# A change to a kernel

A Trainium2 kernel in Tile. Each change is traced through the code before it is run; then its result is given, and at the end why.

## The inputs

From the reference program:

~~~python
D_MODEL = 1024
BATCH = 1
SEQ = 2048
DEPTH = 1
DEC_BATCH = 8
DEC_SEQ = 4
PAST_LEN = 16384
PAGE_SIZE = 128
D_MIX = D_MODEL
GLA_WIDTH = D_MIX // 2
GLA_HEADS = 4
GLA_DK = GLA_WIDTH // 2 // GLA_HEADS
GLA_DV = GLA_WIDTH // GLA_HEADS
GLA_RANK = 16
GLA_TAU = 16.0
GLA_CHUNK = 64
SGU_WIDTH = D_MIX - GLA_WIDTH
SGU_HEADS = 4
SGU_DH = SGU_WIDTH // SGU_HEADS
SGU_CHUNK = 128
N_MEM = 256
MEM_HEADS = 4
MEM_DH = D_MODEL // MEM_HEADS
D_FF = 2816
CONV_W = 3
EPS = 1e-6
QK_COLS = GLA_HEADS * GLA_DK
SPLIT_SIZES = (QK_COLS, QK_COLS, GLA_WIDTH, GLA_WIDTH, GLA_RANK, SGU_WIDTH, SGU_WIDTH)
D_IN = 2 * QK_COLS + 2 * GLA_WIDTH + GLA_RANK + 2 * SGU_WIDTH
kernel_name = "hymba_gla_sgu_mem_convffn_step"
_drawn_inputs = setup_inputs
def setup_inputs(seed: int = 0) -> dict:
    key = jax.random.key(seed)
    ks = iter(jax.random.split(key, 40))
    nrm = lambda shape, s=1.0: jax.random.normal(next(ks), shape, jnp.float32) * s
    L = DEPTH
    return {
        "x_prompt": nrm((BATCH, SEQ, D_MODEL)),
        "x_sample": nrm((DEC_BATCH, DEC_SEQ, D_MODEL)),
        "mem_prompt": nrm((BATCH, N_MEM, D_MODEL)),
        "state_gla": nrm((L, DEC_BATCH, GLA_HEADS, GLA_DK, GLA_DV), 0.5),
        "state_conv": nrm((L, DEC_BATCH, CONV_W - 1, D_FF)),
        "cache_mem_k": nrm((L, DEC_BATCH, N_MEM, MEM_HEADS, MEM_DH)),
        "cache_mem_v": nrm((L, DEC_BATCH, N_MEM, MEM_HEADS, MEM_DH)),
        "g_mix": 1.0 + nrm((L, D_MODEL), 0.02),
        "w_in": nrm((L, D_MODEL, D_IN), D_MODEL ** -0.5),
        "w_alpha": nrm((L, GLA_RANK, QK_COLS), GLA_RANK ** -0.5),
        "b_alpha": nrm((L, QK_COLS), 0.02),
        "g_gla_out": 1.0 + nrm((L, GLA_HEADS, GLA_DV), 0.02),
        "g_sgu": 1.0 + nrm((L, SGU_HEADS, SGU_DH), 0.02),
        "w_s": nrm((L, SGU_HEADS, SGU_CHUNK, SGU_CHUNK), 0.5 * SGU_CHUNK ** -0.5),
        "b_s": 1.0 + nrm((L, SGU_HEADS, SGU_CHUNK), 0.02),
        "w_out": nrm((L, D_MIX, D_MODEL), D_MIX ** -0.5),
        "g_x": 1.0 + nrm((L, D_MODEL), 0.02),
        "g_mem": 1.0 + nrm((L, D_MODEL), 0.02),
        "wq_x": nrm((L, D_MODEL, D_MODEL), D_MODEL ** -0.5),
        "wk_x": nrm((L, D_MODEL, D_MODEL), D_MODEL ** -0.5),
        "wv_x": nrm((L, D_MODEL, D_MODEL), D_MODEL ** -0.5),
        "wo_x": nrm((L, D_MODEL, D_MODEL), D_MODEL ** -0.5),
        "g_ffn": 1.0 + nrm((L, D_MODEL), 0.02),
        "w_gate": nrm((L, D_MODEL, D_FF), D_MODEL ** -0.5),
        "w_up": nrm((L, D_MODEL, D_FF), D_MODEL ** -0.5),
        "conv_w": nrm((L, CONV_W, D_FF), CONV_W ** -0.5),
        "conv_b": nrm((L, D_FF), 0.02),
        "w_down": nrm((L, D_FF, D_MODEL), D_FF ** -0.5),
        "g_final": 1.0 + nrm((D_MODEL,), 0.02),
    }
def setup_inputs(seed=0):
    import zlib
    import numpy as np
    out = dict(_drawn_inputs(seed))
    spreads = {}
    factors = {'b_alpha': 6.378,
     'g_gla_out': 6.49,
     'g_sgu': 8.709,
     'b_s': 6.72,
     'g_x': 8.0,
     'g_mem': 2.875,
     'g_ffn': 7.531,
     'conv_b': 17.265,
     'g_final': 20.514}
    for name, (base, spread) in spreads.items():
        noise = np.random.default_rng([zlib.crc32(name.encode()), seed]).standard_normal(out[name].shape)
        drawn = base * np.exp(spread * noise) if base else spread * noise
        out[name] = __import__('jax').numpy.asarray(drawn.astype(out[name].dtype))
    for name, factor in factors.items():
        out[name] = (out[name] * factor).astype(out[name].dtype)
    return out
~~~

## The kernel

This version passes the check below. Parts that the changes do not touch are left out, as marked.

~~~python
from contextlib import ExitStack
from types import SimpleNamespace as NS_
import concourse.bass as bass
import concourse.tile as tile
from concourse import mybir
from concourse.masks import make_identity
from concourse._compat import with_exitstack
F32 = mybir.dt.float32
F32R = mybir.dt.float32r
U8 = mybir.dt.uint8
AF = mybir.ActivationFunctionType
ALU = mybir.AluOpType
# ... lines 13 to 41 left out
):
    nc = tc.nc
    act, dve, pool, pe = nc.scalar, nc.vector, nc.gpsimd, nc.tensor
    cp = ctx.enter_context(tc.tile_pool(name="cp", bufs=1))
    up = ctx.enter_context(tc.tile_pool(name="up", bufs=NU))
    tp_ = ctx.enter_context(tc.tile_pool(name="tp", bufs=NT))
    xp = ctx.enter_context(tc.tile_pool(name="xp", bufs=4))
    wp = ctx.enter_context(tc.tile_pool(name="wp", bufs=NW))
    npool = ctx.enter_context(tc.tile_pool(name="npool", bufs=8))
    dp = ctx.enter_context(tc.tile_pool(name="dp", bufs=1, space=DRAM))
    accp = ctx.enter_context(tc.tile_pool(name="accp", bufs=4, space=PSUM))
# ... lines 53 to 55 left out
    def T_(name, dt=F32):
        return tp_.tile([128, TM], dt, tag="T", name=name)
    def X(name, dt=F32):
        return xp.tile([128, 512], dt, tag="X", name=name)
    def acc(name):
        return accp.tile([128, 512], F32, tag="acc", name=name)
# ... lines 62 to 65 left out
    def const(shape, name, dt=F32):
        return cp.tile(shape, dt, tag=name, name=name)
    def split(hi, lo, src, lo_eng=None):
        act.activation(hi, src, AF.Copy)
        (lo_eng or dve).tensor_tensor(lo, src, hi.bitcast(F32), ALU.subtract)
# ... lines 71 to 79 left out
        pe.matmul(ps, wh, xl, start=False, stop=False)
        pe.matmul(ps, wl, xh, start=False, stop=last)
        return out
    def wraw(name):
        return wp.tile([128, 2 * TM], F32, tag="wraw", name=f"r_{name}", bufs=NRAW)
    def wload(w, k0, nk, m0, mw, name):
        raw = wraw(name)
        r3 = raw[:, :nk * mw].rearrange("p (k m) -> p k m", k=nk)
        nc.sync.dma_start(r3, w[k0 * 128:(k0 + nk) * 128, m0:m0 + mw].rearrange("(k p) m -> p k m", p=128))
        return r3
    def wsplit(raw, name, lo_eng=None):
        sh = list(raw.shape)
        hi = wp.tile(sh, F32R, tag="whi", name=f"h_{name}")
        lo = wp.tile(sh, F32R, tag="wlo", name=f"l_{name}")
        split(hi, lo, raw, lo_eng)
# ... lines 95 to 99 left out
    def wready(src, name):
        def load():
            out = []
            for x, tag in enumerate(("whi", "wlo")):
# ... lines 104 to 108 left out
    def wkeep(dst, *spec):
        def load():
            out = wunit(*spec)
            for x, t in enumerate(out):
# ... lines 113 to 120 left out
            t = wp.tile([128, 2, 4, 128], F32R, tag=("whi", "wlo")[w7n[0] % 2], name=name)
# ... lines 122 to 125 left out
    def seven_make(raw, hi, lo, plain, sums, u, name):
# ... lines 127 to 135 left out
        for x, t in enumerate((hi, lo)):
# ... lines 137 to 140 left out
        for i, t in enumerate((s13, s24)):
# ... lines 142 to 147 left out
            split(sh[:, :512], sl[:, :512], t[:, :512])
            for x, o in enumerate((sh, sl)):
                nc.sync.dma_start(d[:, :, x, ks], v(o[:, :512].bitcast(F32)))
    def seven_tokens(a, b, H, name, apart=False):
        B11, B12, B21, B22 = a[:, :H], a[:, H:2 * H], b[:, :H], b[:, H:2 * H]
        t13, t24 = T_(f"t13{name}"), T_(f"t24{name}")
        lo_, hi_ = slice(0, H), slice(H, 2 * H)
        one = U(f"w1{name}", F32R)
        split(one[:, lo_], one[:, hi_], B11)
# ... lines 157 to 159 left out
        if apart:
            split(th[:, lo_], tl[:, lo_], t13[:, lo_])
# ... lines 162 to 164 left out
        for nm, src, first, second in (("b", b, "A12", "S4"), ("u", t24, "S2", "A22"), ("t", t13, "S1", "S3")):
# ... lines 166 to 169 left out
            split(h[:, c], l[:, c], src[:, c])
# ... lines 171 to 178 left out
    def seven_step(plain, sums, get_xs, H, use, name, early=False, then=None):
        seq = ("A11", "S1", "A12", "S2", "S3", "S4", "A22") if early else ("A11", "S2", "S1", "S3", "A12", "S4", "A22")
        joint = 2 * H <= 512 and not early
        units, at = [], {}
        for nm in seq:
# ... lines 184 to 192 left out
        def fn(*ws):
# ... lines 194 to 196 left out
            xs = get_xs()
            last = len(xs) - 1
# ... lines 199 to 201 left out
            def prod(nm, k0, k1):
# ... lines 203 to 209 left out
                for k in range(k0, k1):
                    mm3(bank[:, i * H:(i + 1) * H], half(nm, 0, k), half(nm, 1, k), *xs[k][nm], k == 0, k == last)
# ... lines 212 to 251 left out
    def flush(before=None):
# ... lines 253 to 260 left out
    def bcast_tokens(rstd, sample, name):
        ps = mps(f"bcp_{name}")
        rh, rl = (npool.tile([128, 4], F32R, tag="n4", name=f"r{x}_{name}", bufs=4) for x in "hl")
        dve.tensor_copy(rh, rstd[:, :4])
        dve.tensor_tensor(rl, rstd[:, :4], rh.bitcast(F32), ALU.subtract)
        for x, r in enumerate((rh, rl)):
            dg = T_(f"dg_{name}{x}", F32R)
# ... lines 268 to 273 left out
        if sample:
            dg = T_(f"dgs_{name}")
# ... lines 276 to 280 left out
    ident = const([128, 128], "ident")
    make_identity(nc, ident)
    ones_r = const([128, 128], "ones", F32R)
    ones = ones_r.bitcast(F32)
    unit = T_("unit")
    pool.memset(unit[:, :128], 1.0)
    pool.tensor_copy(ones_r, unit[:, :128])
    neghalf = const([128, 16], "neghalf")
    pool.memset(neghalf, -0.5)
    junk = const([128, 512], "junk", mybir.dt.bfloat16)
    carry = const([128, FT, 2], "carry")
    sct = const([128, FT, 16], "sct")
# ... lines 293 to 296 left out
    blk = const([NS, NS], "blk")
# ... lines 298 to 301 left out
    blkbc = const([128, 8, NS], "blkbc")
    pool.memset(blkbc, 1.0)
    keep(blkbc, [[-4, 8], [1, NS]], 0, 0)
    keep(blkbc, [[4, 8], [-1, NS]], 3, 0)
    masks = []
    for l in range(7):
        half = 1 << l
        n = 64 // half
        mf = T_(f"mf{l}")
        v = mf[:, :64].rearrange("p (n h) -> p n h", h=half)
        pool.memset(mf[:, :64], 1.0)
        keep(v, [[-2 * half, n], [0, half]], 0, 1)
        keep(v, [[2 * half, n], [0, half]], half - 1, -1)
        m = const([128, 256], f"mask{l}", U8)
        dve.tensor_copy(m.rearrange("p (c i) -> p c i", c=4), mf[:, :64].unsqueeze(1).broadcast_to([128, 4, 64]))
        masks.append(m)
    rep4 = const([NS, 128], "rep4")
    pool.tensor_copy(rep4.rearrange("p (h i) -> p h i", h=4), ident[:NS, :NS].unsqueeze(1).broadcast_to([NS, 4, NS]))
    sum4 = const([128, NS], "sum4")
    dve.tensor_reduce(sum4, ident.rearrange("p (g t) -> p t g", g=4), AX.X, ALU.add)
    sel = const([128, 2], "sel")
    pool.memset(sel, 0.0)
    pool.memset(sel[0:64, 0:1], 1.0)
    pool.memset(sel[64:128, 1:2], 1.0)
    hr = [slice(g * NS, (g + 1) * NS) for g in range(4)]
    sxg = const([128, 8 * NS], "sxg")
    cols_of = {}
    def load_cols(name, *vectors):
        rows = U(f"rows{name}")
        at = {}
        r0 = 0
        for nm, src in vectors:
            n = src.shape[0]
            nc.sync.dma_start(rows[r0:r0 + n, :128], src)
            at[nm] = r0
            r0 += n
        ps = mps(f"colps{name}")
        pe.transpose(ps[:, :r0], rows[:r0, :128], ident[:r0, :r0])
        cols = const([128, r0], f"cols{name}")
        dve.tensor_copy(cols, ps[:, :r0])
        for nm, r in at.items():
            cols_of[nm] = cols[:, r:]
    def gcol(nm, k):
        return cols_of[nm][:, k:k + 1]
    def tiles_of(t):
        return t.rearrange("o (k p) -> (o k) p", p=128)
    def bvec(ap, n, name):
        t = const([128, n], name)
        nc.sync.dma_start(t, ap.partition_broadcast(128))
        return t
    wal = wa = bsb = wsT = wss = None
    def late_constants():
        nonlocal wal, wa, bsb, wsT, wss
        load_cols("b", ("gx", tiles_of(g_x)), ("gffn", tiles_of(g_ffn)),
                  ("cw", conv_w.rearrange("o j (k p) -> (o j k) p", p=128)), ("cb", tiles_of(conv_b)),
                  ("ggla", g_gla_out.rearrange("o h d -> (o h) d")), ("gsgu", g_sgu.rearrange("o h d -> (o h) d")),
                  ("bal", tiles_of(b_alpha)))
        wal = const([128, 256], "wal")
        pool.memset(wal, 0.0)
        for g in range(4):
            nc.sync.dma_start(wal[g * NS:g * NS + 16, :], w_alpha[0])
        war = T_("war")
        war3 = war[:, :128].rearrange("p (k m) -> p k m", m=16)
        nc.sync.dma_start(war3, w_in[0, :, A0:A0 + 16].rearrange("(k p) m -> p k m", p=128))
        wa = const([128, 8, 32], "wa")
        pool.memset(wa, 0.0)
        for k in range(8):
            pool.tensor_scalar(wa[:, k, 0:16], war3[:, k], gcol("gmix", k), None, ALU.mult)
        bsb = bvec(b_s.rearrange("o h i -> (o h i)"), 512, "bsb")
        wsr = T_("wsr")
        nc.sync.dma_start(wsr[:, :512].rearrange("p (h j) -> p h j", h=4), w_s[0].rearrange("h i j -> i h j"))
        wsp = mps("wsp")
        for h in range(4):
            pe.transpose(wsp[:, h * 128:(h + 1) * 128], wsr[:, h * 128:(h + 1) * 128], ident)
        wsT = const([128, 4, 128], "wsT")
        tri = T_("tri")
        pool.memset(tri[:, :128], 1.0)
        pool.affine_select(out=tri[:, :128], in_=tri[:, :128], pattern=[[1, 128]], compare_op=ALU.is_ge, fill=0.0, base=0,
                           channel_multiplier=-1)
        dve.tensor_tensor(wsT, wsp.rearrange("p (h i) -> p h i", h=4),
                          tri[:, :128].unsqueeze(1).broadcast_to([128, 4, 128]), ALU.mult)
        rep = const([4, NS], "rep")
        pool.tensor_copy(rep.rearrange("p (b i) -> p b i", i=4), ident[0:4, 0:4].unsqueeze(1).broadcast_to([4, 8, 4]))
        wss = const([NS, 4, NS], "wss")
        wssp = mps("wssp")
        pe.matmul(wssp[:NS, :16].rearrange("p (h i) -> p h i", h=4), rep, wsT[0:4, :, 0:4], start=True, stop=True)
        for h in range(4):
            dve.tensor_tensor(wss[:, h, :].rearrange("p (b i) -> p b i", i=4), blk3,
                              wssp[:NS, h * 4:(h + 1) * 4].unsqueeze(1).broadcast_to([NS, 8, 4]), ALU.mult)
    def sample_conv():
        scd = state_conv[0].rearrange("b t f -> (b t) f")
        sctp = mps("sctp")
        for j in range(6):
            w = min(512, DFF - j * 512)
            t = T_(f"sc{j}")
            nc.sync.dma_start(t[:16, :w], scd[:, j * 512:j * 512 + w])
            for i in range(w // 128):
                f = j * 4 + i
                pe.transpose(sctp[:, f * 16:(f + 1) * 16], t[:16, i * 128:(i + 1) * 128], ident[:16, :16])
        dve.tensor_copy(sct.rearrange("p f t -> p (f t)"), sctp[:, :FT * 16])
    class Step:
        def __init__(self, fn, units=()):
            self.fn, self.units = fn, list(units)
    def weave(main, *sides):
        out = []
        due = [0.0] * len(sides)
        at = [0] * len(sides)
        for i, m in enumerate(main):
            out.append(m)
            for j, (steps, first, last) in enumerate(sides):
                if i < first:
                    continue
                due[j] = len(steps) * min(1.0, (i - first + 1) / (last - first + 1))
                while at[j] < len(steps) and at[j] < due[j] - 1e-9:
                    out.append(steps[at[j]])
                    at[j] += 1
        for j, (steps, _, _) in enumerate(sides):
            out += steps[at[j]:]
        return out
    def run(steps):
        queue = [(i, u) for i, st in enumerate(steps) for u in st.units]
        cost = lambda u: getattr(u, "cost", 1)
        ready = {}
        made = need = 0
        at = 0
        for i, st in enumerate(steps):
            now[0] = i
            flush(i - 1)
            need += sum(cost(u) for u in st.units)
# ... lines 431 to 441 left out
    for j in range(FT // 2):
        for nm in ("g", "u"):
            plain = dp.tile([128, 3, 2, 4, 128], F32, tag=f"w7{nm}{j}", name=f"w7{nm}{j}")
            sums = dp.tile([128, 4, 2, 4, 128] if nm == "g" else [128, 4, 4, 128], F32, tag=f"s7{nm}{j}", name=f"s7{nm}{j}")
            w7d[nm, j] = plain, sums
    wdd = {}
    for f0, nf in GROUPS:
        for m in range(0, 8, 8 // nf):
            wdd[f0, m] = dp.tile([128, 2, nf, 1024 // nf], F32, tag=f"wd{f0}_{m}", name=f"wd{f0}_{m}")
    mem_st = NS_()
    def mem_load():
        mem = mem_prompt[0]
        mem_st.xt = xt = [[None, None], [None, None]]
        for j in range(2):
            for c in range(2):
                xt[c][j] = t = X(f"mx{c}{j}")
                nc.sync.dma_start(t[:, :512], mem[c * 128:(c + 1) * 128, j * 512:(j + 1) * 512])
    def mem_norm():
        xt, ss = mem_st.xt, narrow("mss")
        mem_st.pair = []
        for k2 in range(4):
            ps = mps(f"mtp{k2}")
            for kk in range(2):
                k = 2 * k2 + kk
                for c in range(2):
                    pe.transpose(ps[:, kk * 256 + c * 128:kk * 256 + (c + 1) * 128],
                                 xt[c][k // 4][:, (k % 4) * 128:(k % 4 + 1) * 128], ident)
            hi, lo = U(f"mh{k2}", F32R), U(f"ml{k2}", F32R)
            for kk in range(2):
                s = slice(kk * 256, (kk + 1) * 256)
                last = split_scaled(hi[:, s], lo[:, s], ps[:, s], gcol("gmem", 2 * k2 + kk))
                mem_st.pair.append((hi[:, s], lo[:, s]))
        for c in range(2):
            for j in range(2):
                behind(last, act.activation(junk, xt[c][j][:, :512], AF.Square,
                                            accum_out=ss[:, 2 * j + c:2 * j + c + 1]))
        dve.tensor_tensor(ss[:, 0:2], ss[:, 0:2], ss[:, 2:4], ALU.add)
        rs = narrow("mrs")
        rstd_of(rs[:, :2], ss[:, :2], 128, 2, 1.0 / D)
        ps = mps("mbc")
        for c in range(2):
            dg = T_(f"mdg{c}")
            dve.tensor_scalar(dg[:, :128], ident, rs[:, c:c + 1], None, ALU.mult)
            pe.matmul(ps[:, c * 128:(c + 1) * 128], ones, dg[:, :128], start=True, stop=True)
        bc = U("mbcs")
        act.activation(bc[:, :256], ps[:, :256], AF.Copy)
        mem_st.rs, mem_st.bc = rs, bc
        mem_st.out, mem_st.t = {}, {}
    def mem_proj(nm, h, od, *ws):
        th, tl, tf = U(f"m{nm}h{h}", F32R), U(f"m{nm}l{h}", F32R), U(f"m{nm}f{h}")
        for dt in range(2):
            ps = acc(f"m{nm}p{h}{dt}")
            ds_ = slice(dt * 128, (dt + 1) * 128)
            for k in range(8):
                wh, wl = ws[k // 4]
                mm3(ps[:, :256], wh[:, k % 4, ds_], wl[:, k % 4, ds_], *mem_st.pair[k], k == 0, k == 7)
            s = slice(dt * 256, (dt + 1) * 256)
            dve.tensor_tensor(tf[:, s], ps[:, :256], mem_st.bc[:, :256], ALU.mult)
            split(th[:, s], tl[:, s], tf[:, s])
        for x, t in enumerate((th, tl)):
            nc.sync.dma_start(kvd[nm, h][:, x], t[:, :512].bitcast(F32))
        if h % 2 == 0:
            mem_st.out[nm] = [U(f"m{nm}o{h}{c}") for c in range(2)]
        for c in range(2):
            ps = mps(f"m{nm}t{h}{c}")
            for d in range(2):
                pe.transpose(ps[:, d * 128:(d + 1) * 128], tf[:, d * 256 + c * 128:d * 256 + (c + 1) * 128], ident)
            dve.tensor_copy(mem_st.out[nm][c][:, (h % 2) * 256:(h % 2 + 1) * 256], ps[:, :256])
            if h % 2:
                nc.sync.dma_start(od[c * 128:(c + 1) * 128, (h - 1) * 256:(h + 1) * 256], mem_st.out[nm][c][:, :512])
    def again(nm, h):
        row = []
        for x in range(2):
            t = X(f"{nm}r{h}{x}", F32R)
            nc.sync.dma_start(t[:, :512].bitcast(F32), kvd[nm, h][:, x])
            row.append(t)
        mem_st.t[nm] = row
    def turn_wq(h, j, raw):
        out = []
        again("k", h)
        for dt in range(2):
            ps = mps(f"wqp{h}{j}{dt}")
            for k in range(4):
                pe.transpose(ps[:, k * 128:(k + 1) * 128], raw[:, k, dt * 128:(dt + 1) * 128], ident)
            hi, lo = U(f"wqh{h}{j}{dt}", F32R), U(f"wql{h}{j}{dt}", F32R)
            split(hi[:, :512], lo[:, :512], ps)
            out.append((hi, lo))
        mem_st.t["w", h, j] = out
    def fold_qk(h, j):
        kh, kl = mem_st.t["k"]
        w = mem_st.t.pop(("w", h, j))
        plain, sums = q7d[h // 2]
        flush()
        for kk in range(2):
            jj = 2 * j + kk
            ps = mps(f"qkp{h}{j}{kk}")
            for k in range(2):
                ks = slice((2 * kk + k) * 128, (2 * kk + k + 1) * 128)
                for dt in range(2):
                    ds_ = slice(dt * 256, (dt + 1) * 256)
                    mm3(ps[:, k * 256:(k + 1) * 256], w[dt][0][:, ks], w[dt][1][:, ks], kh[:, ds_], kl[:, ds_],
                        dt == 0, dt == 1)
            f, hi, lo = U(f"qkf{h}{j}{kk}"), U(f"qkh{h}{j}{kk}", F32R), U(f"qkl{h}{j}{kk}", F32R)
            act.activation(f[:, :512], ps, AF.Copy)
            m0, m1 = slice(0, 256), slice(256, 512)
            if h % 2 == 0:
                mem_st.t["f", jj] = f
                split(hi[:, :512], lo[:, :512], f[:, :512])
                for x, t in enumerate((hi, lo)):
                    put(plain[:, 0:2, x, jj], t[:, :512].bitcast(F32).rearrange("p (s m) -> p s m", s=2))
                continue
            e = mem_st.t.pop(("f", jj))
            split(hi[:, m1], lo[:, m1], f[:, m1])
            for x, t in enumerate((hi, lo)):
                put(plain[:, 2, x, jj], t[:, m1].bitcast(F32))
            t13, t24 = U(f"q13{h}{j}{kk}"), U(f"q24{h}{j}{kk}")
            dve.tensor_tensor(t13[:, m0], f[:, m0], f[:, m1], ALU.add)
            dve.tensor_tensor(t13[:, m1], e[:, m0], f[:, m0], ALU.subtract)
            dve.tensor_tensor(t24[:, m0], t13[:, m0], e[:, m0], ALU.subtract)
            dve.tensor_tensor(t24[:, m1], e[:, m1], t24[:, m0], ALU.subtract)
            for i, t in enumerate((t13, t24)):
                put(sums[:, 2 * i:2 * i + 2, jj], t[:, :512].rearrange("p (s m) -> p s m", s=2))
    def fold_vo(h, jh, wu):
        if jh == 0:
            again("v", h)
        vh, vl = mem_st.t["v"]
        wh, wl = wu
        flush()
        for mt in range(2):
# ... lines 571 to 575 left out
            split(hi[:, :512], lo[:, :512], ps)
            kk = 2 * h + mt
            for x, t in enumerate((hi, lo)):
# ... lines 579 to 581 left out
    for nm, w, od in (("k", wk_x, o_mem_k), ("v", wv_x, o_mem_v)):
        od = od[0, 0].rearrange("m h d -> m (h d)")
        for h in range(4):
            mem_steps.append(Step(lambda a, b, nm=nm, h=h, od=od: mem_proj(nm, h, od, a, b),
                                  [(w[0], 4 * j, 4, h * 256, 256, f"w{nm}{h}{j}") for j in range(2)]))
    qk_steps = []
    for h, j in ((2 * i + hh, j) for i in range(2) for j in range(2) for hh in range(2)):
        qk_steps.append(Step(lambda a, h=h, j=j: turn_wq(h, j, a), [wraw_unit(wq_x[0], 4 * j, 4, h * 256, 256, f"wqf{h}{j}")]))
        qk_steps.append(Step(lambda h=h, j=j: fold_qk(h, j)))
    vo_steps = [Step(lambda a, h=h, jh=jh: fold_vo(h, jh, a), [(wo_x[0], 2 * h, 2, jh * 512, 512, f"wof{h}{jh}")])
# ... lines 592 to 594 left out
    def wmake(w, k0, nk, m0, mw, name, dst, u):
        def load():
            raw = wload(w, k0, nk, m0, mw, name)
# ... lines 598 to 601 left out
    def fm_step(w, m0, get_xs, sample, evac, name, make=None):
        def fn(*ws):
            xs = get_xs()
            for mm in range(2):
                ms = slice(mm * 128, (mm + 1) * 128)
                for ci, (c0, cw) in enumerate(chunks_of(sample)):
                    ps = acc(f"a_{name}{mm}{ci}")
                    for k in range(8):
                        wh, wl = ws[k // 4]
                        mm3(ps[:, :cw], wh[:, k % 4, ms], wl[:, k % 4, ms], xs[k][0][:, c0:c0 + cw],
                            xs[k][1][:, c0:c0 + cw], k == 0, k == 7)
                    evac(mm, ps[:, :cw], c0, cw)
# ... lines 614 to 616 left out
    def tm_steps(w, m0, get_xs, sample, evac, name, apart=None):
        ps = {}
        held = []
        def spread(j):
            if j == 1:
                ps["q"] = mps(f"t_{name}q")
            for k, raw in reversed(held):
                pe.matmul(ps["q"][hr[k % 4]], sxg[:, k * NS:(k + 1) * NS], raw, start=j == 1, stop=j == 3)
            held.clear()
            if j == 3:
                ps["t"] = T_(f"t_{name}t")
                act.activation(ps["t"][:, :512], ps["q"], AF.Copy)
        def fn(j, wu):
            xs = get_xs()
# ... lines 631 to 635 left out
            for c in range(4):
# ... lines 637 to 639 left out
                for kk in range(2):
                    k = 2 * j + kk
                    mm3(ps[c], xs[k][0][:, cs], xs[k][1][:, cs], wh[:, kk], wl[:, kk], k == 0, k == 7)
# ... lines 643 to 659 left out
    def norm_in_steps(B):
# ... lines 661 to 673 left out
        def first():
            B.xss, B.xrs, B.xt = narrow(f"xss{s}"), narrow(f"xrs{s}"), {}
            B.h = [U(f"h{s}_{k}") for k in range(8)]
            B.xs = []
# ... lines 678 to 697 left out
            load(3)
        def smp():
            sp = mps(f"xts{s}")
            for k in range(8):
                pe.transpose(sp[:, k * NS:(k + 1) * NS],
                             B.xt[4][k // 4][:NS, (k % 4) * 128:(k % 4 + 1) * 128], ident[:NS, :NS])
            for k in range(8):
                dve.tensor_copy(B.h[k][:, SB:TM], sp[:, k * NS:(k + 1) * NS])
        def rstd():
            dve.tensor_tensor(B.xss[:, 0:4], B.xss[:, 0:4], B.xss[:, 5:9], ALU.add)
            rstd_of(B.xrs[:, :4], B.xss[:, :4], 128, 4, 1.0 / D)
            if sample:
                dve.tensor_tensor(B.xss[:NS, 4:5], B.xss[:NS, 4:5], B.xss[:NS, 9:10], ALU.add)
                rstd_of(B.xrs[:NS, 4:5], B.xss[:NS, 4:5], NS, 1, 1.0 / D)
        def bcast():
            B.xbc = bcast_tokens(B.xrs, sample, f"x{s}")
        def xn(k):
            hi, lo = U(f"xh{s}_{k}", F32R), U(f"xl{s}_{k}", F32R)
            split_scaled(hi[:, :T], lo[:, :T], B.h[k][:, :T], gcol("gmix", k))
            B.xs.append((hi, lo))
            if sample:
                dve.tensor_scalar(sxg[:, k * NS:(k + 1) * NS], B.h[k][:, SB:TM], gcol("gmix", k), None, ALU.mult)
        out = [first] + [lambda k2=k2: trans(0, k2) for k2 in range(4)] + [second]
        if sample:
            out.append(smp)
        out += [lambda k2=k2: trans(1, k2) for k2 in range(4)]
        out += [lambda k=k: xn(k) for k in range(8)] + [rstd, bcast]
        return [Step(f) for f in out]
    def carry_sample(B, prev):
        def fn():
            for k in range(8):
                pool.tensor_tensor(B.h[k][:, SB:TM], prev.h[k][:, SB:TM], smp.d[:, k * NS:(k + 1) * NS], ALU.add)
        return Step(fn)
    def proj_steps(B):
        s, sample = B.s, B.mix_sample
        T = TM if sample else SB
        nt = 5 if sample else 4
        w = w_in[0]
        xs = lambda: B.xs
        def ev_tm(key, f):
            def evac(ps, c, n):
                if c == 0:
                    B.__dict__[key] = [U(f"{key}{s}{c}") for c in range(nt)]
                f(B.__dict__[key][c][:n, :512], ps, B.xrs[:n, c:c + 1])
            return evac
        def ev_fm(key, i0, f):
            def evac(mm, ps, c0, cw):
                i = i0 + mm
                if c0 == 0:
                    B.__dict__.setdefault(key, {})[i] = U(f"{key}{s}{i}")
                f(B.__dict__[key][i][:, c0:c0 + cw], ps, B.xbc[:, c0:c0 + cw])
            return evac
        scaled = lambda o, i, f: dve.tensor_scalar(o, i, f, None, ALU.mult)
        times = lambda o, i, f: dve.tensor_tensor(o, i, f, ALU.mult)
        def gelu_times(o, i, f):
            dve.tensor_tensor(o, i, f, ALU.mult)
            act.activation(o, o, AF.Gelu_apprx_tanh)
        def a_fn():
            B.aT = T_(f"aT{s}")
            for ci, (c0, cw) in enumerate(chunks_of(sample)):
                ps = mps(f"ap{s}{ci}")
                for k in range(8):
                    pe.matmul(ps[hr[k % 4], :cw], wa[:, k], B.h[k][:, c0:c0 + cw], start=k < 4, stop=k >= 4)
                dve.tensor_tensor(B.aT[:, c0:c0 + cw], ps[:, :cw], B.xbc[:, c0:c0 + cw], ALU.mult)
        out = tm_steps(w, SV0, xs, sample, ev_tm("sv", lambda o, i, f: act.activation(o, i, AF.Gelu_apprx_tanh, scale=f)), f"ws{s}")
        out.append(Step(a_fn))
        out.append(fm_step(w, K0, xs, sample, ev_fm("k", 0, times), f"wk{s}"))
        out.append(fm_step(w, Q0, xs, sample,
                           ev_fm("q", 0, lambda o, i, f: dve.scalar_tensor_tensor(o, i, 0.125, f, ALU.mult, ALU.mult)), f"wq{s}"))
        out += tm_steps(w, V0, xs, sample, ev_tm("v", scaled), f"wv{s}")
        out += [fm_step(w, U0 + h * 128, xs, sample, ev_fm("u", h, gelu_times), f"wu{s}{h}") for h in (0, 2)]
        out += tm_steps(w, R0, xs, sample, ev_tm("r", lambda o, i, f: act.activation(o, i, AF.Silu, scale=f)), f"wr{s}",
                        (lambda: B.last_mix) if sample else None)
        return out
    def norm_of(src, ss, c, n):
        for h in range(4):
            act.activation(junk[:n, :128], src[:n, h * 128:(h + 1) * 128], AF.Square,
                           accum_out=ss[:n, c * 4 + h:c * 4 + h + 1])
    def rstd_of20(rs, ss, sample, inv):
        rstd_of(rs[:, :16], ss[:, :16], 128, 16, inv)
        if sample:
            rstd_of(rs[:NS, 16:20], ss[:NS, 16:20], NS, 4, inv)
    def sgu_steps(B):
        s, sample = B.s, B.mix_sample
        T = TM if sample else SB
        nt = 5 if sample else 4
        def stats():
            B.sss, B.srs = narrow(f"sss{s}", 20), narrow(f"srs{s}", 20)
            for c in range(nt):
                norm_of(B.sv[c], B.sss, c, 128 if c < 4 else NS)
            rstd_of20(B.srs, B.sss, sample, 1.0 / 128)
            B.cat = [None] * 8
        def scale(c):
            n = 128 if c < 4 else NS
            v3 = B.sv[c][:n, :512].rearrange("p (h d) -> p h d", h=4)
            dve.tensor_tensor(v3, v3, B.srs[:n, 4 * c:4 * c + 4].unsqueeze(2).broadcast_to([n, 4, 128]), ALU.mult)
            if c == 4:
                gb, so = T_("gsgub"), T_("svo")
                nc.sync.dma_start(gb[:NS, :512], g_sgu.rearrange("o h d -> (o h d)").partition_broadcast(NS))
                pool.tensor_tensor(so[:NS, :512], B.sv[4][:NS, :512], gb[:NS, :512], ALU.mult)
                nc.sync.dma_start(o_sgu_v[0].rearrange("b t h d -> (b t) (h d)"), so[:NS, :512])
        def mix(h):
            hs_ = slice(h * 128, (h + 1) * 128)
            ps = mps(f"zp{s}{h}")
            for c in range(4):
                B.last_mix = pe.matmul(ps[:, c * 128:(c + 1) * 128], B.sv[c][:, hs_], wsT[:, h, :], start=True, stop=True)
            z = T_(f"z{s}{h}")
            g = gcol("gsgu", h)
            dve.scalar_tensor_tensor(z[:, :SB].rearrange("p (c i) -> p c i", c=4),
                                     ps.rearrange("p (c i) -> p c i", c=4), g,
                                     bsb[:, hs_].unsqueeze(1).broadcast_to([128, 4, 128]), ALU.mult, ALU.add)
            if sample:
                ps = mps(f"zps{s}{h}")
                pe.matmul(ps[:, :NS], B.sv[4][:NS, hs_], wss[:, h, :], start=True, stop=True)
                dve.scalar_tensor_tensor(z[:, SB:TM].rearrange("p (c i) -> p c i", i=4),
                                         ps[:, :NS].rearrange("p (c i) -> p c i", i=4), g,
                                         bsb[:, h * 128:h * 128 + 4].unsqueeze(1).broadcast_to([128, 8, 4]),
                                         ALU.mult, ALU.add)
            pool.tensor_tensor(z[:, :T], z[:, :T], B.u[h][:, :T], ALU.mult)
            hi, lo = U(f"ch{s}{4 + h}", F32R), U(f"cl{s}{4 + h}", F32R)
            split(hi[:, :T], lo[:, :T], z[:, :T], pool)
            B.cat[4 + h] = (hi, lo)
        out = [stats] + [lambda c=c: scale(c) for c in range(nt)] + [lambda h=h: mix(h) for h in range(4)]
        return [Step(f) for f in out]
    state = {0: None, 1: None}
    def gla_steps(B):
# ... lines 824 to 827 left out
        def gates():
# ... lines 829 to 836 left out
            for p in range(2):
                b, t, bias = U(f"b{s}{p}"), T_(f"lgt{s}{p}"), gcol("bal", p)
                for c0, c1 in ((0, SB), (SB, TM))[:2 if sample else 1]:
                    ps = mps(f"lgp{s}{p}{c0}")
                    pe.matmul(ps[:, :c1 - c0], wal[:, p * 128:(p + 1) * 128], B.aT[:, c0:c1], start=True, stop=True)
                    act.activation(t[:, c0:c1], ps[:, :c1 - c0], AF.Abs, bias=bias)
                    dve.tensor_scalar(b[:, c0:c1], ps[:, :c1 - c0], bias, 0.0, ALU.add, ALU.min)
# ... lines 844 to 860 left out
        def diag(p):
            dgp = mps(f"dgp{s}{p}")
            dgs = narrow(f"dgs{s}{p}")
            pr = T_(f"pr{s}{p}")
# ... lines 865 to 878 left out
        def level(p, l):
# ... lines 880 to 886 left out
            e = T_(f"e{s}{p}{l}")
# ... lines 888 to 895 left out
            kr = T_(f"kr{s}{p}{l}")
# ... lines 897 to 924 left out
        def decay(p):
            e0 = T_(f"e0{s}{p}")
# ... lines 927 to 936 left out
            kh = T_(f"kh{s}{p}")
# ... lines 938 to 960 left out
        def states(p):
# ... lines 962 to 968 left out
            t = T_(f"S{s}{p}")
# ... lines 970 to 997 left out
        def smp(p):
            s0 = [s0_of.pop((p, i)) for i in range(2)]
            ps = mps(f"ops{s}{p}")
            for hh in range(2):
# ... lines 1002 to 1004 left out
                qm = T_(f"qm{h}")
                qm3 = qm[:, :256].rearrange("p (b i) -> p b i", b=8)
                pool.tensor_tensor(qm3, blkbc, B.qz[h][:, SB:TM].unsqueeze(1).broadcast_to([128, 8, NS]), ALU.mult)
                for bb in range(8):
                    sl = slice((bb % 4) * 128, (bb % 4 + 1) * 128)
                    pe.matmul(ps[hr[bb % 4], os_], qm3[:, bb], s0[bb // 4][:, sl], start=0 < bb < 4, stop=bb >= 4)
            ot = T_(f"ot{p}")
            dve.tensor_copy(ot[:, :256], ps[:, :256])
            for i in range(2):
                kv = mps(f"kvs{p}{i}")
                so = T_(f"so{p}{i}")
# ... lines 1016 to 1029 left out
        def onorm(c):
# ... lines 1031 to 1033 left out
            t = T_(f"osq{s}{c}")
# ... lines 1035 to 1042 left out
        def back(h):
# ... lines 1044 to 1048 left out
            split_scaled(hi[:, :SB], lo[:, :SB], ps, gcol("ggla", h))
            if sample:
                ps = mps(f"otps{s}{h}")
                pe.transpose(ps[:, :NS], B.o[4][:NS, hs_], ident[:NS, :NS])
                split_scaled(hi[:, SB:TM], lo[:, SB:TM], ps[:, :NS], gcol("ggla", h))
# ... lines 1054 to 1067 left out
    def out_proj_steps(B, unit, src, g, name, sample, first, finished, keep=None, seven=False,
# ... lines 1069 to 1073 left out
        def half(m2, k0, last, begin=True, end=True):
            def fn(wu):
# ... lines 1076 to 1079 left out
                for i in range(2):
                    m = 2 * m2 + i
                    ms = slice(i * 128, (i + 1) * 128)
                    for ci, (c0, cw) in enumerate(chunks_of(sample)):
                        cs = slice(c0, c0 + cw)
                        ps = acc(f"a_{name}{s}{k0}{m}{ci}") if begin else open_.pop(m)
                        for k in range(4):
                            mm = mm3(ps[:, :cw], wh[:, k, ms], wl[:, k, ms], x[k0 + k][0][:, cs], x[k0 + k][1][:, cs],
# ... lines 1088 to 1090 left out
                        if end:
                            dve.tensor_tensor(B.h[m][:, cs], ps[:, :cw], B.h[m][:, cs], ALU.add)
# ... lines 1093 to 1096 left out
            return Step(fn, [unit(k0, m2)])
        def finish(m):
            if seven:
                t = T_(f"{name}g{s}{m}")
                act.activation(t[:, :TH], B.h[m][:, :TH], AF.Copy, scale=gcol(g, m))
# ... lines 1102 to 1105 left out
            else:
                hi, lo = U(f"{name}h{s}{m}", F32R), U(f"{name}l{s}{m}", F32R)
                split_scaled(hi[:, :TH], lo[:, :TH], B.h[m][:, :TH], gcol(g, m))
                B.hn.append((hi, lo))
            if keep:
                dve.tensor_scalar(keep()[:, m * NS:(m + 1) * NS], B.h[m][:, SB:TM], gcol(g, m), None, ALU.mult)
            t = T_(f"{name}q{s}{m}")
# ... lines 1113 to 1138 left out
    def attention_steps(B):
        s, sample = B.s, B.mix_sample
        B.ao = [None] * 8
        B.p = {}
        def scales():
# ... lines 1144 to 1146 left out
            if sample:
                smp.rp, smp.rn = const([128, 1], "srp"), const([128, 1], "srn")
# ... lines 1149 to 1153 left out
        def score(i, nm):
            plain, sums = q7d[i]
            def fn(wu):
# ... lines 1157 to 1167 left out
                if nm == "A11":
                    q[0] = T_(f"p{s}{i}0")
                    act.activation(q[0][:, :512], ps, AF.Copy)
                elif nm == "S2":
                    q[3], q[1] = T_(f"p{s}{i}3"), T_(f"p{s}{i}1")
# ... lines 1173 to 1176 left out
                elif nm == "S3":
                    q[2] = T_(f"p{s}{i}2")
# ... lines 1179 to 1194 left out
        def soften(i, j):
            mx = narrow(f"mx{s}{i}{j}")
            p, c0 = B.p[i][j], 2 * (j % 2)
            dve.tensor_reduce(mx[:, 0:2], p[:, :512].rearrange("p (t m) -> p t m", t=2), AX.X, ALU.max)
            dve.tensor_tensor(mx[:, 0:2], mx[:, 0:2], B.rn[:, c0:c0 + 2], ALU.mult)
            for c in range(2):
                pt = p[:, c * 256:(c + 1) * 256]
                act.activation(pt, pt, AF.Exp, bias=mx[:, c:c + 1], scale=B.rp[:, c0 + c:c0 + c + 1],
# ... lines 1203 to 1207 left out
        def turn(h):
            for mt in range(2):
# ... lines 1210 to 1214 left out
                split(hi[:, :SB], lo[:, :SB], ps)
# ... lines 1216 to 1218 left out
    def sample_steps():
        def of_row(src, bb, name):
            t = T_(name)
# ... lines 1222 to 1226 left out
        def project(w, of, got, name):
            st = {}
            def part(m, j, raw):
                if m % 2 == 0 and j == 0:
                    st["ps"] = mps(f"{name}p{m}")
                for k in range(4):
                    pe.matmul(st["ps"][hr[k], (m % 2) * 256:(m % 2 + 1) * 256], of(4 * j + k), raw[:, k],
                              start=j == 0, stop=j == 1)
                if m % 2 and j:
                    t = T_(f"{name}t{m}")
                    dve.tensor_copy(t[:, :512], st["ps"])
# ... lines 1238 to 1279 left out
        def scores(bb):
# ... lines 1281 to 1283 left out
            for dt in range(2):
                for h in (3, 2, 1, 0):
                    a = (2 * h + dt) * NS
                    pe.matmul(smp.sc[hr[h], :256], qm[:, a:a + NS], cur["kT"][h][:, dt * 256:(dt + 1) * 256],
                              start=bb == 0 and dt == 0, stop=bb == 7 and dt == 1)
        def soft():
            mx = narrow("smx")
            sc = smp.sc
            pt = T_("sp")
# ... lines 1293 to 1304 left out
        def sums(bb):
# ... lines 1306 to 1308 left out
            for mt in range(2):
                for h in (3, 2, 1, 0):
                    a = mt * 128 + h * NS
                    v = cur["v", h // 2][mt]
                    pe.matmul(smp.op[hr[h], :256], pm[:, a:a + NS], v[:, (h % 2) * 256:(h % 2 + 1) * 256],
                              start=bb == 0 and mt == 0, stop=bb == 7 and mt == 1)
        def turned():
            smp.o = U("sos")
            ps = mps("soT")
            t = T_("sot")
# ... lines 1319 to 1331 left out
    def ffn_steps(B, last=False):
# ... lines 1333 to 1338 left out
        def gate_tile(f):
            g = T_(f"g{s}{f}")
# ... lines 1341 to 1346 left out
        def gate_put(eng, f, src, c0, cw):
            g, gs = cur["g", f]
            e = min(c0 + cw, SB)
            eng.tensor_tensor(g[:, 2 + c0:2 + e], src[:, :e - c0], B.fbc[:, c0:e], ALU.mult)
            if c0 + cw > SB:
                eng.tensor_tensor(gs[:, :, 2:6], src[:, SB - c0:cw].rearrange("p (b i) -> p b i", i=4),
                                  B.fbc[:, SB:TM].rearrange("p (b i) -> p b i", i=4), ALU.mult)
        def gate(j):
            def evac(mm, ps, c0, cw):
                f = 2 * j + mm
                if c0 == 0:
                    cur["g", f] = gate_tile(f)
                gate_put(dve, f, ps, c0, cw)
                if c0 + cw >= SB:
# ... lines 1361 to 1377 left out
        def conv(f):
            g, gs3 = cur.pop(("g", f))
            pool.tensor_copy(carry[:, f, :], g[:, SB:SB + 2])
            w0, w1, w2, cb = gcol("cw", f), gcol("cw", FT + f), gcol("cw", 2 * FT + f), gcol("cb", f)
            c = T_(f"c{s}{f}")
# ... lines 1383 to 1394 left out
        def upp(j):
            def evac(mm, ps, c0, cw):
                f = 2 * j + mm
                if c0 == 0:
# ... lines 1399 to 1401 left out
                cs = slice(c0, c0 + cw)
                dve.tensor_tensor(c[:, cs], ps, c[:, cs], ALU.mult)
                split(hi[:, cs], lo[:, cs], c[:, cs])
            return fm_step(w_up[0], j * 256, lambda: B.hn, sample, evac, f"wup{s}{j}", w7d["u", j])
        def upp7(j):
            f = 2 * j
            H = T // 2
            def use(*q):
                for i in range(2):
# ... lines 1411 to 1413 left out
                    split(acts[f + i][0][:, :T], acts[f + i][1][:, :T], c[:, :T])
# ... lines 1415 to 1427 left out
        def last_rows(*ws):
# ... lines 1429 to 1434 left out
            def finish(c, ss):
                for j in range(2):
                    y = cur["free"] if (c, j) == (2, 1) else T_(f"y{s}{c}{j}")
# ... lines 1438 to 1474 left out
        def down(f0, nf, m):
            nm = 8 // nf
            def fn(wu):
                wh, wl = wu
                for mm in range(nm):
                    ms = slice(mm * 128, (mm + 1) * 128)
                    for ci, (c0, cw) in enumerate(chunks_of(sample)):
                        ps = acc(f"d{s}{f0}{m + mm}{ci}")
                        cs = slice(c0, c0 + cw)
                        for k in range(nf):
                            hi, lo = acts[f0 + k]
                            mm3(ps[:, :cw], wh[:, k, ms], wl[:, k, ms], hi[:, cs], lo[:, cs], k == 0, k == nf - 1)
                        dve.tensor_tensor(B.h[m + mm][:, cs], ps[:, :cw], B.h[m + mm][:, cs], ALU.add)
# ... lines 1488 to 1506 left out
    def final_steps(B):
        s, sample = B.s, B.ffn_sample
        gfin = []
        def part(c):
            if c == 0:
                for j in range(2):
                    t = U(f"gf{s}{j}")
                    nc.sync.dma_start(t[:, :512], g_final[j * 512:(j + 1) * 512].partition_broadcast(128))
                    gfin.append(t)
            n = 128 if c < 4 else NS
            dst = y_prompt[0, s * SB + c * 128:s * SB + (c + 1) * 128, :] if c < 4 else \
                y_sample.rearrange("b t d -> (b t) d")
            ss = narrow(f"yss{s}{c}")
            pss = []
            for j in range(2):
                ps = mps(f"yp{s}{c}{j}")
                for i in range(4):
                    pe.transpose(ps[:n, i * 128:(i + 1) * 128], B.h[4 * j + i][:, c * 128:c * 128 + n], ident)
                act.activation(junk[:n], ps[:n], AF.Square, accum_out=ss[:n, j:j + 1])
                pss.append(ps)
            dve.tensor_tensor(ss[:n, 2:3], ss[:n, 0:1], ss[:n, 1:2], ALU.add)
            rstd_of(ss[:n, 3:4], ss[:n, 2:3], n, 1, 1.0 / D)
            for j in range(2):
                y = T_(f"y{s}{c}{j}")
                dve.scalar_tensor_tensor(y[:n, :512], pss[j][:n], ss[:n, 3:4], gfin[j][:n, :512], ALU.mult, ALU.mult)
                nc.sync.dma_start(dst[:, j * 512:(j + 1) * 512], y[:n, :512])
        return [Step(lambda c=c: part(c)) for c in range(5 if sample else 4)]
    def conv_out_steps(src, n, dst, name):
        def part(j):
            nf = min(4, FT - 4 * j)
            ps = mps(f"{name}p{j}")
            for i in range(nf):
                pe.transpose(ps[:n, i * 128:(i + 1) * 128], src[:, 4 * j + i, :], ident)
            t = T_(f"{name}t{j}")
            dve.tensor_copy(t[:n, :nf * 128], ps[:n, :nf * 128])
            nc.sync.dma_start(dst[:, j * 512:j * 512 + nf * 128], t[:n, :nf * 128])
        return [Step(lambda j=j: part(j)) for j in range(6)]
    blocks = []
    for s in range(NSB):
        B = NS_()
        B.s, B.mix_sample, B.ffn_sample = s, s == SAMPLE_MIX, s == SAMPLE_FFN
        blocks.append(B)
    load_cols("a", ("gmem", tiles_of(g_mem)), ("gmix", tiles_of(g_mix)))
    mem_load()
    steps = [Step(mem_norm)]
    norm = norm_in_steps(blocks[0])
    steps += weave(mem_steps, (norm, 0, 11), ([Step(late_constants)], 2, 2))
    after = []
    for s, B in enumerate(blocks):
        proj = proj_steps(B)
        gla, gtail = gla_steps(B)
        nlast = 4 if B.mix_sample else 3
        sgu_st = sgu_steps(B)
        nst = len(sgu_st) - 4
        keep = None
        if B.mix_sample:
            def keep():
                if not hasattr(smp, "x"):
                    smp.x = U("smpx")
                return smp.x
        w1, w2, stat = out_proj_steps(B, lambda k0, m2, s=s: (w_out[0], k0, 4, m2 * 256, 256, f"wo{s}{k0}{m2}"),
                                      lambda B=B: B.cat, "gx", "wo", B.mix_sample, 4, B.mix_sample, keep, seven=True, whole=not B.mix_sample)
        early = [Step(sample_conv)] if B.ffn_sample else []
        folds = [(qk_steps, 0, 10), (vo_steps, 11, 19)] if s == 0 else []
        steps += weave(proj + w1, *folds, (after, 0, 5), (sgu_st[:1], 6, 6), (early, 1, 1), (sgu_st[1:nst], 11, 11), (sgu_st[nst:nst + 2], 12, 13), (sgu_st[nst + 2:], 16, 16), (gla[:1], 4, 4), (gla[1:2], 6, 6), (gla[2:12], 8, 10), (gla[12:-nlast], 10, 13), (gla[-nlast:], 16, 16), (gtail, 16 + B.mix_sample, 18 + B.mix_sample))
        scales, sc, turns = attention_steps(B)
        x1, x2, xstat = out_proj_steps(B, lambda k0, m2, s=s: wready(vod[k0 // 4][:, m2], f"wx{s}{k0}{m2}"),
                                       lambda B=B: B.ao, "gffn", "wx", False, 0, B.ffn_sample, seven=s > 0, whole=True)
        steps += w2 + [stat, scales]
        steps += weave(sc + x1, (turns[:2], 8, 9), (turns[2:3], 13, 13), (turns[3:], 14, 14))
        fstart, fmain, flast = ffn_steps(B, s == NSB - 1)
        B.xstat = xstat.fn
        steps += x2 + ([xstat, fstart] if s == 0 else [])
        sides = []
        if B.mix_sample:
            sides.append((sample_steps(), 1, len(fmain) - 5))
        if s + 1 == NSB:
            ncs = conv_out_steps(carry, 2, o_state_conv[0, 0], "nc")
            sides.append((ncs[:4], 30, 36))
        steps += weave(fmain[:-4], *sides)
        if s + 1 < NSB:
            after = final_steps(B)
            nxt = blocks[s + 1]
            norm = norm_in_steps(nxt)
            if nxt.ffn_sample:
                norm.append(carry_sample(nxt, B))
            steps += weave(fmain[-4:] + flast, (norm, 0, 4))
            if B.ffn_sample:
                after += conv_out_steps(sct, 16, o_state_conv_s[0].rearrange("b t f -> (b t) f"), "ncs")
        else:
            steps += fmain[-4:-2] + flast[:1] + fmain[-2:] + ncs[4:] + flast[1:]
            after = []
    run(steps + after)
_INS = ["x_prompt", "x_sample", "mem_prompt", "state_gla", "state_conv", "cache_mem_k", "cache_mem_v",
        "g_mix", "w_in", "w_alpha", "b_alpha", "g_gla_out", "g_sgu", "w_s", "b_s", "w_out",
        "g_x", "g_mem", "wq_x", "wk_x", "wv_x", "wo_x",
        "g_ffn", "w_gate", "w_up", "conv_w", "conv_b", "w_down", "g_final"]
_OUTS = [(1, 2048, 1024), (8, 4, 1024), (1, 1, 4, 64, 128), (1, 1, 2, 2816), (1, 1, 256, 4, 256),
         (1, 1, 256, 4, 256), (1, 8, 4, 64, 128), (1, 8, 2, 2816), (1, 8, 4, 4, 128)]
def kernel(**inputs):
    import numpy as _np
    import concourse.bacc as _bacc
    import concourse.tile as _tile
    from concourse import mybir as _mybir
    from concourse.bass_utils import run_bass_kernel_spmd as _run
    nc = _bacc.Bacc("TRN2", target_bir_lowering=False, num_devices=1)
    arrays, args = {}, []
    for name in _INS:
        a = _np.ascontiguousarray(inputs[name])
        arrays[f"in_{name}_dram"] = a
        args.append(nc.dram_tensor(f"in_{name}_dram", a.shape, _mybir.dt.from_np(a.dtype), kind="ExternalInput").ap())
    for i, shape in enumerate(_OUTS):
        args.append(nc.dram_tensor(f"out_{i}_dram", shape, F32, kind="ExternalOutput").ap())
    with _tile.TileContext(nc, schedule_with_timeline_sim=True) as tc:
        hymba_step_kernel(tc, *args)
    r = _run(nc, [arrays], core_ids=[0])
    return tuple(r.results[0][f"out_{i}_dram"] for i in range(len(_OUTS)))
~~~

## The check

Each version is built for the chip and then run in the instruction-level simulator with its race detector on. The run must end, and the outputs must be finite and agree with the reference within bounds. A version can fail by a data race, a semaphore race, a deadlock, NaN or inf, wrong values, a read of memory that it has not written, or a refusal by the build. The simulator fills memory that was never written with NaN and refuses most reads of bytes that still belong to an earlier tile. Tile gives a tile its slot at its first write; tiles of one tag take their slots in the order in which the code first writes them, while other ready work may be reordered; a deadlock over slots is found when the kernel is built.

## Change 1, to the kernel above

~~~diff
--- before.py
+++ after.py
@@ -363,10 +363,12 @@
         war = T_("war")
         war3 = war[:, :128].rearrange("p (k m) -> p k m", m=16)
         nc.sync.dma_start(war3, w_in[0, :, A0:A0 + 16].rearrange("(k p) m -> p k m", p=128))
-        wa = const([128, 8, 32], "wa")
-        pool.memset(wa, 0.0)
-        for k in range(8):
-            pool.tensor_scalar(wa[:, k, 0:16], war3[:, k], gcol("gmix", k), None, ALU.mult)
+        wa = [const([128, 8, 32], f"wa{x}", F32R) for x in "hl"]
+        blank = T_("blank")
+        pool.memset(blank[:, :256], 0.0)
+        for t in wa:
+            pool.tensor_copy(t, blank[:, :256].rearrange("p (k m) -> p k m", m=32))
+        split(wa[0][:, :, 0:16], wa[1][:, :, 0:16], war3)
         bsb = bvec(b_s.rearrange("o h i -> (o h i)"), 512, "bsb")
         wsr = T_("wsr")
         nc.sync.dma_start(wsr[:, :512].rearrange("p (h j) -> p h j", h=4), w_s[0].rearrange("h i j -> i h j"))
@@ -756,8 +758,11 @@
             B.aT = T_(f"aT{s}")
             for ci, (c0, cw) in enumerate(chunks_of(sample)):
                 ps = mps(f"ap{s}{ci}")
-                for k in range(8):
-                    pe.matmul(ps[hr[k % 4], :cw], wa[:, k], B.h[k][:, c0:c0 + cw], start=k < 4, stop=k >= 4)
+                for k0 in (0, 4):
+                    for i, (x, y) in enumerate(((0, 0), (0, 1), (1, 0))):
+                        for k in range(k0, k0 + 4):
+                            pe.matmul(ps[hr[k % 4], :cw], wa[x][:, k], B.xs[k][y][:, c0:c0 + cw],
+                                      start=k < 4 and i == 0, stop=k >= 4 and i == 2)
                 dve.tensor_tensor(B.aT[:, c0:c0 + cw], ps[:, :cw], B.xbc[:, c0:c0 + cw], ALU.mult)
         out = tm_steps(w, SV0, xs, sample, ev_tm("sv", lambda o, i, f: act.activation(o, i, AF.Gelu_apprx_tanh, scale=f)), f"ws{s}")
         out.append(Step(a_fn))
~~~

### Trace

1. The diff, hunk by hunk.
Hunk 1 (`late_constants`): the F32 constant `wa` [128, 8, 32] becomes two float32r constants `wah`, `wal` of that shape in pool `cp` (`bufs=1`, tag = name). A new T tile `blank` is zeroed by GpSimd and copied into both. `split` fills columns 0:16 from `war3`. The `gmix` scaling of the weight goes.
Hunk 2 (`a_fn`): 8 plain matmuls per chunk on `B.h[k]` become 24 float32r matmuls on `B.xs[k][y]`, with outputs `ps[hr[k % 4], :cw]` in one `mps` tile and new `start`/`stop` flags.

2. Arithmetic. `xn(k)` writes `B.xs[k]` by `split_scaled(hi[:, :T], lo[:, :T], B.h[k][:, :T], gcol("gmix", k))`, so the gain now sits on the activation side and `war3` enters unscaled. The pairs (0,0), (0,1), (1,0) give hi·hi, hi·lo, lo·hi, and only lo·lo is dropped. `gmix` is applied once, and `B.xbc` still follows the matmuls.

3. New names. `f"wa{x}"` for x in "hl" gives "wah" and "wal". `const` calls `cp.tile(shape, dt, tag=name, name=name)`. A few lines earlier the same function has `wal = const([128, 256], "wal")`. Do the two tiles share a tag? They do: both carry tag "wal" in `cp`, opened with `bufs=1`. Sizes: 256 × 4 = 1024 bytes for the first, 8 × 32 × 4 = 1024 bytes for the second. One slot of 1024 bytes per partition serves two tiles.

4. First writes under tag "wal", in code order. The gate weight: `pool.memset(wal, 0.0)`, then four DMAs `wal[g * NS:g * NS + 16, :]`. The lo tile: `pool.tensor_copy(t, blank...)` on the second trip of `for t in wa`. The gate weight takes the slot first. The lo tile gets it only when the gate weight is released, which follows its last reader.

5. Readers of the gate weight: `pe.matmul(ps[:, :c1 - c0], wal[:, p * 128:(p + 1) * 128], B.aT[:, c0:c1], start=True, stop=True)` in `gates()`, for p = 0, 1, in every block (`gla_steps(B)` runs for each s). Even the first, block 0 with p = 0, reads `B.aT`.

6. Writers of `B.aT`: `dve.tensor_tensor(B.aT[:, c0:c0 + cw], ps[:, :cw], B.xbc[...], ALU.mult)`, which reads `ps` after all 24 matmuls. Block 0, chunk 0, k0 = 0: i = 0 and i = 1 use `wa[0]`, and i = 2 is (x, y) = (1, 0), which reads `wa[1][:, 0..3]`. That tile is written by the zero copy and then by `dve.tensor_tensor(lo, src, hi.bitcast(F32), ALU.subtract)` in `split`.

7. The chain: the release of the gate weight needs the `gates()` matmuls; those need `B.aT`; `B.aT` needs the i = 2 matmuls; those need `wa[1]`; the first write of `wa[1]` needs the slot that the gate weight holds. Can reordering break it? Every link is a data dependency or the slot, and the first-write order within a tag is fixed. The reverse order would be no better, since `wa[1]` is read again in block 1 after block 0's gates. No printed line gives the tag a second buffer. The cycle holds on every schedule, and a deadlock over slots is found at build. Whether the builder objects earlier to two tiles with the name "wal" is not decided by any printed line.

8. `blank`: `pool.memset(blank[:, :256], 0.0)` covers the 256 columns = 8 × 32 that both copies read. Each Q7 core reads the partitions that it wrote itself, and Tile tracks the read after write. Columns 16:32 of both `wa` tiles hold zeros, so rows 16..31 of each quadrant of `aT` are written as finite zeros. The tile is released after the copy into `wa[1]`, so it stays pinned behind step 7, as does `war`, which the subtract reads.

9. Operands of hunk 1. GpSimd copies SBUF to SBUF, F32 into float32r, with no PSUM operand. `split` has ScalarE write `wa[0][:, :, 0:16]` (128 × 8 × 16, step 32 between rows of 16) from `war3` of shape [128, 8, 16], and VectorE reads two SBUF inputs that both start at partition 0. Shapes agree and the starts are multiples of 4 bytes. The removed `tensor_scalar` loop takes with it only a wait on the `gmix` columns, which `xn` holds for itself.

10. PSUM flags. The definition of NS is left out; `rep4` as [NS, 128] with h = 4 makes NS = 32, so `hr` is partitions 0, 32, 64, 96. Quadrant 0: k = 0 with i = 0 (start), 1, 2, then k = 4 with i = 0, 1, 2 (stop). Quadrant 3: k = 3 likewise, then k = 7. Each quadrant has one start, on its first write, and six products. The Trainium skill, "PSUM — Partial Sum Buffer", states that a first matmul clears the bits of the bank only on the quadrants it writes and that groups in different quadrants are independent. It also warns that float32r matmuls force col_grp to 0xf, with clearing measured to follow the written quadrants. All four starts come in the first four matmuls, and each writes 32 partitions, so by the measured rule no start wipes a neighbour's sum.

11. Is a float32r matmul with a 32-column weight legal at output partitions 32, 64 and 96? The printed float32r matmuls through `mm3` write from partition 0, and the printed `hr[...]` outputs use F32 operands. With col_grp forced to 0xf the column tile is in doubt; the Trainium skill does not say whether the build accepts it. A refusal here is possible and would come while tracing, ahead of scheduling. This stays open.

12. The moved read. `B.xs[k]` is written on `[:, :T]` for k = 0..7 in `norm_in_steps`, and T there is defined in lines left out; `fm_step` reads the same slices `xs[k][0][:, c0:c0 + cw]` over `chunks_of(sample)` with the same `sample`, and `xn` writes them before `proj_steps` runs. The tiles are still read by the K, Q, V, U and R steps after `a_fn`, so their U slots live no longer than before. `cp` grows by at most 1 KiB; the total cannot be formed, as NU, NT, NW and TM are left out.

13. Weighing. The slot cycle on tag "wal" (steps 3 to 7) is certain on every schedule and follows from printed lines. A refusal of the float32r column-tile matmul or of the repeated name would be met earlier, but rests on behaviour that nothing here states. The arithmetic, the flags and the coverage of writes close. The forecast is that the build should stop on a deadlock: `wa[1]` waits for the one slot of tag "wal", whose holder waits on `B.aT`.

Verdict before the run: it deadlocks (chance of passing: 2 in 100).

### Result

The version deadlocked.

~~~text
DeadlockException: Deadlock detected!
Tile wal_663 (needed by I-667, InstTensorCopy from kernel.py::370) is waiting for a slot of tag 'wal' (without tag= or offset=, a tile's tag is its name) of pool 'cp' (bufs=1); all of that tag's slots are held by wal_654.
Tile kr20_2035 (needed by I-2036, InstDMACopy from kernel.py::518) is waiting for a slot of tag 'X' of pool 'xp' (bufs=4); all of that tag's slots are held by kr20_1732, kr21_1734, kr30_1856, kr31_1858.
Tile t_wv00_1913 (needed by I-1914, InstMatmult from kernel.py::79) is waiting for a slot of tag 'acc' of pool 'accp' (bufs=4); all of that tag's slots are held by a_wk000_1672, a_wk010_1699, a_wq000_1762, a_wq010_1789.
Tile r_wof00_2150 (needed by I-2151, InstDMACopy from kernel.py::88) is waiting for a slot of tag 'wraw' of pool 'wp' (bufs=5); all of that tag's slots are held by r_wqf20_1423, r_wqf21_1754, r_wqf30_1664, r_wqf31_1854, r_wu001_2029.
Tile h_wu001_2031 (needed by I-2033, InstActivation from kernel.py::69) is waiting for a slot of tag 'whi' of pool 'wp' (bufs=5); all of that tag's slots are held by h_wu000_1993, h_wv00_1668, h_wv01_1728, h_wv02_1758, h_wv03_1909.
If the tiles on a line above must be live at the same time, raise bufs= for their tag or give some of them another tag.
  line 1625, in kernel: with _tile.TileContext(nc, schedule_with_timeline_sim=True) as tc:
~~~

## Trying a fix

Steps 3 to 7 found it: `wal_663`, the low half made by `f"wa{x}"` and first written by I-667 at line 370, waits in pool `cp` (`bufs=1`) for the slot of `wal_654`, the gate weight. The other waiting tiles queue behind it. The low half needs its own tag.

~~~diff
--- before.py
+++ after.py
@@ -364,5 +364,5 @@
         war3 = war[:, :128].rearrange("p (k m) -> p k m", m=16)
         nc.sync.dma_start(war3, w_in[0, :, A0:A0 + 16].rearrange("(k p) m -> p k m", p=128))
-        wa = [const([128, 8, 32], f"wa{x}", F32R) for x in "hl"]
+        wa = [const([128, 8, 32], f"wa_split_{x}", F32R) for x in "hl"]
         blank = T_("blank")
         pool.memset(blank[:, :256], 0.0)
~~~

The tags `wa_split_h` and `wa_split_l` match no printed name, so both halves and the gate weight hold separate slots and the cycle is gone. Pool `cp` grows by 1024 bytes per partition over the failing version; its total is not printed. The message comes from scheduling, so tracing accepted the float32r matmuls at partitions 32, 64 and 96. Their execution and the space remain the risks, and a pass is likely. Chance of passing: 83 in 100.

The patched version was refused by the build.

~~~text
DOES NOT COMPILE: (Matmult: I-1534)Source Kernel "kernel:"File "kernel.py",line 764 [INTERNAL_ERROR] [NCC_IXCG864] ISA check failed
 6# 0x000055F4FC41259B in bin/walrus_driver
[cut]
~~~

### A second try, on top of the first

The first fault is gone; one that it hid now shows. Scheduling ended, and codegen refuses Matmult I-1534 of line 764, `pe.matmul(ps[hr[k % 4], :cw], wa[x][:, k], ...)`, with NCC_IXCG864; the cut message names no field. Step 11 left this open. The likely reason is the column tile: the Trainium skill, "PSUM — Partial Sum Buffer", says a float32r matmul forces col_grp to 0xf, while this 32-column weight writes at partitions 0, 32, 64 and 96. A repair must keep float32r but use a full-width output, as `mm3` does in `fm_step`. Windows of 128 columns over weights packed 16 apart supply it. Rows past 15 then hold other products, so `wal` must be zero there. F32 bitcasts would drop the float32r that the change introduced.

~~~diff
--- before.py
+++ after.py
@@ -359,15 +359,14 @@
         wal = const([128, 256], "wal")
         pool.memset(wal, 0.0)
-        for g in range(4):
-            nc.sync.dma_start(wal[g * NS:g * NS + 16, :], w_alpha[0])
+        nc.sync.dma_start(wal[0:16, :], w_alpha[0])
         war = T_("war")
         war3 = war[:, :128].rearrange("p (k m) -> p k m", m=16)
         nc.sync.dma_start(war3, w_in[0, :, A0:A0 + 16].rearrange("(k p) m -> p k m", p=128))
-        wa = [const([128, 8, 32], f"wa_split_{x}", F32R) for x in "hl"]
+        wa = [const([128, 240], f"wa_split_{x}", F32R) for x in "hl"]
         blank = T_("blank")
-        pool.memset(blank[:, :256], 0.0)
+        pool.memset(blank[:, :240], 0.0)
         for t in wa:
-            pool.tensor_copy(t, blank[:, :256].rearrange("p (k m) -> p k m", m=32))
-        split(wa[0][:, :, 0:16], wa[1][:, :, 0:16], war3)
+            pool.tensor_copy(t, blank[:, :240])
+        split(wa[0][:, :128], wa[1][:, :128], war[:, :128])
         bsb = bvec(b_s.rearrange("o h i -> (o h i)"), 512, "bsb")
         wsr = T_("wsr")
@@ -759,9 +758,8 @@
             for ci, (c0, cw) in enumerate(chunks_of(sample)):
                 ps = mps(f"ap{s}{ci}")
-                for k0 in (0, 4):
-                    for i, (x, y) in enumerate(((0, 0), (0, 1), (1, 0))):
-                        for k in range(k0, k0 + 4):
-                            pe.matmul(ps[hr[k % 4], :cw], wa[x][:, k], B.xs[k][y][:, c0:c0 + cw],
-                                      start=k < 4 and i == 0, stop=k >= 4 and i == 2)
+                for k in range(8):
+                    ks = slice(k * 16, k * 16 + 128)
+                    mm3(ps[:, :cw], wa[0][:, ks], wa[1][:, ks], B.xs[k][0][:, c0:c0 + cw],
+                        B.xs[k][1][:, c0:c0 + cw], k == 0, k == 7)
                 dve.tensor_tensor(B.aT[:, c0:c0 + cw], ps[:, :cw], B.xbc[:, c0:c0 + cw], ALU.mult)
         out = tm_steps(w, SV0, xs, sample, ev_tm("sv", lambda o, i, f: act.activation(o, i, AF.Gelu_apprx_tanh, scale=f)), f"ws{s}")
~~~

Each output now covers partitions 0 to 127, the form `fm_step` already builds. The last window ends at 112 + 128 = 240, all written. Rows 0 to 15 sum the eight tiles; the finite rest meets zeros in `wal`. The weights take 960 bytes each, less than before. Remaining risks are a left-out reader of `B.aT` that expects the four groups, and a bound on the gate values. A pass is likely. Chance of passing: 86 in 100.

The patched version passed the check.

The run confirms both repairs together in the simulator, not on a chip. The rename cures the slot cycle, and the full-width windows remove the refused form. The column tile stays a likely reading: the run does not show that a repair "must" use "a full-width output", since the refused loop also holds 32-column matmuls at partition 0 (`k` = 0 and 4), the message does not tell which output I-1534 writes, and 32 columns at partition 0 alone were not tried. Given up are the four quadrant sums and the copies of `w_alpha`. The left-out part of `mm3` and left-out readers of `B.aT` were taken on trust.

## Why change 1 failed

`const` passes the name as the tag: `cp.tile(shape, dt, tag=name, name=name)`, and `cp` has `bufs=1`. The rule comes from the check's description and the message: a tile takes its slot at its first write and waits until a holder of that tag frees it. In the earlier kernel the gate weight was the sole tile of its tag, and the projection weight was called "wa".

The deadlock hid a second fault. The build's ISA check comes after scheduling and refused a float32r matmul with a 32-column weight and an output at `hr[k % 4]`. The error names no field. The likely rule, from the forced col_grp that step 10 cites, is that such a matmul cannot be confined to a column tile. On that reading the earlier kernel was protected because `wa` and `B.h[k]` are F32 there. The patched version keeps float32r and writes all 128 partitions from partition 0. Rows past 15 carry unwanted products, which the zero rows of `wal` cancel.

On a chip. The build stops while the instructions are being ordered, so no program exists and nothing reaches a chip.

The trace in hindsight. The forecast of the deadlock was right, and steps 3 and 7 decide it. The first run settles what step 7 left open: the build reached scheduling, so the repeated name raised no earlier refusal of its own. After the rename the other stalls were gone too, so they were consequences. Step 11 rightly doubted the float32r matmuls but put a refusal "while tracing, ahead of scheduling", and step 13 "earlier" than the deadlock; it came after scheduling, at the ISA check. The last run bears out the arithmetic of step 2, since the patched version keeps the gain on the activation side and the split products. The interleaved flags of step 10 never reached the simulator, as the patched version has one group per chunk. Step 10 inferred NS = 32 from `rep4`; step 12 rested on the left-out T, `chunks_of` and pool sizes, and the patched version fits.

To carry over. When a change builds tile names from a format string and the helper uses the name as the tag in a `bufs=1` pool, expand each name and compare it with the tags already in that pool. On a match, check whether any reader of the first holder depends on the second tile, directly or through other tiles and slots. When it also changes a matmul's dtype, look for a printed matmul of that dtype with the same weight width and output partitions; a deadlock found first can hide a later refusal.
